# A change to a kernel

A Trainium2 kernel in raw Bass. Each change is traced through the code before it is run; then its result is given, and at the end why.

## The inputs

From the reference program:

~~~python
D_MODEL = 1024
BATCH = 1
SEQ = 256
DEPTH = 2
DN_ALPHA = (2.0 * DEPTH) ** 0.25
DN_BETA = (8.0 * DEPTH) ** -0.25
LN_EPS = 1e-5
NEG_INF = -1e30
D_FF = 256 * ((8 * D_MODEL // 3 + 255) // 256)
MACARON_WEIGHT = 0.5
CONV_CH = D_MODEL
CONV_WIDTH = 31
SSM_D_INNER = D_MODEL
SSM_HEAD_DIM = 64
SSM_HEADS = SSM_D_INNER // SSM_HEAD_DIM
SSM_GROUPS = 4
SSM_HEADS_PER_GROUP = SSM_HEADS // SSM_GROUPS
SSM_STATE = 128
SSM_CONV_WIDTH = 4
SSM_CHUNK = 256
SSM_CONV_DIM = SSM_D_INNER + 2 * SSM_GROUPS * SSM_STATE
NSA_HEAD_DIM = 64
NSA_HEADS = D_MODEL // NSA_HEAD_DIM
NSA_KV_HEADS = 4
NSA_GQA = NSA_HEADS // NSA_KV_HEADS
CMP_LEN = 32
CMP_STRIDE = 16
CMP_HIDDEN = 2 * NSA_HEAD_DIM
SEL_BLOCK = 64
N_SELECT = 16
WINDOW = 512
Q_BLOCK = 64
FORCED_SCORE = 1e4
ROPE_THETA = 10000.0
N_BRANCH = 3
A_IN = 2 * CONV_CH
B_IN = 2 * SSM_D_INNER + 2 * SSM_GROUPS * SSM_STATE + SSM_HEADS
C_IN = NSA_HEADS * NSA_HEAD_DIM + 6 * NSA_KV_HEADS * NSA_HEAD_DIM + 3 * NSA_HEADS
def setup_inputs(seed=0):
    out = dict(first_inputs(seed))
    for name, value in second_inputs(seed + 1).items():
        if name != "x":
            out[name + "_2"] = value
    return out
def setup_inputs(seed=0):
    import zlib
    import numpy as np
    out = dict(_drawn_inputs(seed))
    spreads = {}
    factors = {'ada_b': 8.0,
     'conv_a_b': 8.0,
     'norm_a_g': 8.0,
     'norm_a_b': 8.0,
     'ssm_conv_b': 8.0,
     'ssm_a_log': 2.668,
     'ssm_d': 6.433,
     'ssm_norm_w': 8.0,
     'cmp_pe_k': 8.0,
     'cmp_pe_v': 8.0,
     'cmp_k_w1': 8.0,
     'cmp_k_w2': 8.0,
     'cmp_v_w1': 4.925,
     'cmp_v_w2': 4.173,
     'norm_mix_2': 3.054,
     'att_q_norm_2': 8.0,
     'att_k_norm_2': 8.0,
     'att_sinks_2': 61.792,
     'm_head_norm_2': 7.019}
    for name, (base, spread) in spreads.items():
        noise = np.random.default_rng([zlib.crc32(name.encode()), seed]).standard_normal(out[name].shape)
        drawn = base * np.exp(spread * noise) if base else spread * noise
        out[name] = __import__('jax').numpy.asarray(drawn.astype(out[name].dtype))
    for name, factor in factors.items():
        out[name] = (out[name] * factor).astype(out[name].dtype)
    return out
~~~

## The kernel

This version passes the check below. Parts that the changes do not touch are left out, as marked.

~~~python
from contextlib import ExitStack
import numpy as np
import concourse.bass as bass
from concourse import mybir
F32 = mybir.dt.float32
F32R = mybir.dt.float32r
BF16 = mybir.dt.bfloat16
ALU = mybir.AluOpType
ACT = mybir.ActivationFunctionType
AX = mybir.AxisListType.X
P = 128
S = 256
D = 1024
ND = D // P
DEPTH = 2
RING = 9
# ... lines 17 to 83 left out
CON = offsets([("ident", 128), ("mean", 128), ("ones", 128), ("neg", 128), ("tri", 384), ("eps", 1), ("eps2", 1),
# ... lines 85 to 88 left out
def constants():
# ... lines 90 to 94 left out
    put(con, CON, "ident", np.eye(P, dtype=f))
    put(con, CON, "mean", np.full((P, P), 1.0 / D, f))
    put(con, CON, "ones", np.ones((P, P), f))
    put(con, CON, "neg", np.where(p[None, :] > p[:, None], NEG, 0.0))
    tri = (p[:, None] <= p[None, :]).astype(f)
    tri3 = np.concatenate([tri, np.ones((P, P), f), tri], 1)
# ... lines 101 to 137 left out
    ang = (np.arange(S, dtype=f)[:, None] * inv[None, :]).T
    cos, sin = np.ones((64, S), f), np.zeros((64, S), f)
    cos[0:8] = cos[8:16] = np.cos(ang)
    sin[0:8] = sin[8:16] = np.sin(ang)
    for name, tab, by in (("cosq", cos, 0.125), ("sinq", sin, 0.125), ("cosk", cos, 1.0), ("sink", sin, 1.0)):
        put(con2, CON2, name, np.tile(tab, (2, 1)) * f(by))
    put(con2, CON2, "tri8", tri3 * f(0.125))
    return con, con1, con2
# ... lines 146 to 152 stand in the diff
    def __init__(self, per_layer, landed, done, earlier=None):
        self.n, self.landed, self.done, self.earlier = per_layer, landed, done, earlier
    def landed_before(self, slot):
        return DEPTH * self.earlier.uses(slot) if self.earlier else 0
    def done_before(self):
        return DEPTH * self.earlier.n if self.earlier else 0
    def uses(self, slot):
        return (self.n - slot + RING - 1) // RING
# ... lines 161 to 166 left out
SIGNALS1 = dict(
    layer_done=1, par=16, umod=24, uhi=24, ulo=24, hi=6 * NF + MIX1, lo=4 * NF, lo_g=2 * NF + MIX1,
    normed=1, aside=16, back=16, silu=2 * NF, hid=2 * NF, hidhi=2 * NF, hidlo=2 * NF, scaled=24, resid=24, mu=4, cent=32,
# ... lines 170 to 173 left out
SIGNALS2 = dict(
# ... lines 175 to 177 left out
    umod=16, uhi=16, ulo=16, hi=2 * NF2 + MIX2, lo=NF2, lo_g=NF2 + MIX2, aside=16, back=16)
class Buffers:
    pass
def memory(nc, ctx):
# ... lines 182 to 196 left out
    eb = sb("eb", 2048)
# ... lines 198 to 214 left out
    m.con_of = lambda name, n=P, at=0: m.con[:, CON[name] + at:CON[name] + at + n]
    m.conb = sb("conb", max(CON1["all"], CON2["all"]))
    m.par = sb("par", PAR1["all"])
    m.cvec = sb("cvec", 16)
    m.mod = sb("mod", 72)
    m.sc1 = sb("sc1", 24)
    m.raw = sb("raw", 48)
    m.raw_moved = sb("raw_moved", 40)
# ... lines 223 to 229 stand in the diff
    m.hid, m.hidlo = tiles(pt[:, 768:1536], 3), tiles(ptr[:, 768:1536], 3)
    m.hidhi = tiles(ptr[:, 1536:2304], 3)
    m.apad = tiles(ap_[:], ND)
    m.merged = tiles(ap_[:, 0:ND * S], ND)
    m.ac = tiles(ac[:], ND)
    m.oT = m.ac
    m.xpad = tiles(xp[:], NXB)
# ... lines 237 to 245 left out
    m.kp = [eb[:, 0:960].rearrange("p (j c) -> p j c", j=16), eb[:, 1024:1984].rearrange("p (j c) -> p j c", j=16)]
# ... lines 247 to 275 left out
    m.mm = pt[:, 768:1536].rearrange("p (b t) -> p b t", b=2)
    m.e = eb[:].rearrange("p (b r k) -> p b r k", b=2, r=4)
    m.ptt = pt[:].rearrange("p (b k r q) -> p b k r q", b=4, k=2, r=4)
    m.qk_raw = [ac[:, i * 256:(i + 1) * 256] for i in range(5)]
    m.hsq = [eb[:, i * 256:(i + 1) * 256] for i in range(5)]
# ... lines 281 to 297 left out
    m.ps = ctx.enter_context(nc.psum_tensor("ps", [P, 8, 512], F32))
# ... lines 299 to 308 left out
def product3(mm, out, m, i, k, xh, xl, start, stop, cols=(0, P), **kw):
    a, b = k * P + cols[0], k * P + cols[1]
    hi, lo = high_of(m, i)[:, a:b], low_of(m, i)[:, a:b]
    mm(out, hi, xh, start=start, stop=False, **kw)
    mm(out, hi, xl, start=False, stop=False, **kw)
    return mm(out, lo, xh, start=False, stop=stop, **kw)
def product3_tokens(mm, out, m, i, k, xh, xl, start, stop, cols=(0, P)):
    a, b = k * P + cols[0], k * P + cols[1]
    hi, lo = high_of(m, i)[:, a:b], low_of(m, i)[:, a:b]
    mm(out, xh, hi, start=start, stop=False)
    mm(out, xl, hi, start=False, stop=False)
    return mm(out, xh, lo, start=False, stop=stop)
def two(ps, bank, a=0, n=256):
    return ps[:, bank, a:a + 2 * n].rearrange("p (n t) -> p n t", n=2)
def stream_weights(sp, m, source, stream):
    def load(l, i, rounds=0):
        src = source[bass.ds(l * stream.n + i + rounds * RING, 1)].rearrange("a p n -> (a p) n")
        at = (i % RING) * 1024
        sp.dma_start(m.ring[:, at:at + 1024], src).then_inc(stream.landed[i % RING], 16)
    whole = stream.n // RING
    with sp.Fori(0, DEPTH) as l:
        for s in range(RING):
            if stream.earlier:
                sp.wait_ge(stream.done, stream.earlier.done_value(DEPTH - 1, stream.earlier.last(s)))
            sp.wait_ge(stream.done, stream.done_value(l, stream.last(s) - stream.n))
            load(l, s)
        with sp.Fori(0, whole - 1) as it:
            for s in range(RING):
                sp.wait_ge(stream.done, stream.done_value(l, s, it))
                load(l, RING + s, it)
# ... lines 339 to 348 stand in the diff
    landed, done = stream.landed, stream.done
    mm = nc.tensor.matmul
    def layer(l):
        at = lambda name, k: l * SIGNALS1[name] + k
        landed_at = lambda i, rounds=0: stream.landed_value(l, i, rounds)
        done_at = lambda i, rounds=0: stream.done_value(l, i, rounds)
        c1 = lambda name, n=P, at=0: m.conb[:, CON1[name] + at:CON1[name] + at + n]
        def project(i, out):
# ... lines 357 to 362 left out
        def accumulate_ones(bank, src, signal, k0, ones):
            for n in range(ND):
                t.wait_ge(sem[signal], at(signal, k0 + n + 1))
                last = mm(ps[:, bank, 0:S], ones, src[:, n], start=n == 0, stop=n == ND - 1)
# ... lines 367 to 372 left out
        def ffn(q, cb, per):
# ... lines 374 to 386 left out
            def down(i, f, fk, rounds=0, last=False):
                t.wait_ge(sem["lo_g"], at("lo_g", q * (NF + MIX1) + fk + 1))
                t.wait_ge(sem["hidlo"], at("hidlo", q * NF + fk + 1))
                for n in range(ND):
                    x = product3(mm, ps[:, n // 2, (n % 2) * S:(n % 2 + 1) * S], m, i, n, m.hidhi[:, f % 3],
                                 m.hidlo[:, f % 3], start=False, stop=last, skip_group_check=True)
                x.then_inc(done, 1)
            up(cb, 0, 0)
# ... lines 395 to 402 stand in the diff
                down(cb + 3 * f + 1, f - 1, f - 1)
            down(cb + 65, 21, 21, last=True)
        ffn(0, C_FFN0, 3)
        layer_norm((0,), m.h, m.u, 4, 5, ("resid", 0))
        unit = lambda j: 4 + j % 4
        j = 0
        for n in range(8):
            if n >= 4:
# ... lines 411 to 463 left out
        def out_product(i, out, src):
            t.wait_ge(landed[i % RING], landed_at(i))
# ... lines 466 to 482 left out
        for b in range(2):
            t.wait_ge(sem["kpe"], at("kpe", b + 1))
            for c in range(2):
                i = C_CK + 2 * b + c
                t.wait_ge(landed[i % RING], landed_at(i))
# ... lines 488 to 511 left out
        ident16 = m.con[0:16, CON["ident"]:CON["ident"] + 16]
# ... lines 513 to 521 left out
        tri, ones = con("tri"), con("ones")
# ... lines 523 to 525 left out
        mm(ps[:, b, 16:32], ones, adt[0], start=True, stop=False)
# ... lines 527 to 530 left out
        for h in range(4):
# ... lines 532 to 540 left out
            for n in range(4):
                f = 4 * (h % 2) + n
                last = nc.tensor.transpose(ps[:, unit(j), n * P:(n + 1) * P],
                                           m.xc[:, f, (h // 2) * P:(h // 2 + 1) * P], con("ident"))
# ... lines 545 to 547 left out
            t.wait_ge(sem["mm"], at("mm", h + 1))
# ... lines 549 to 555 left out
        for g in range(4):
# ... lines 557 to 564 left out
            for r in range(4):
# ... lines 566 to 576 left out
                mm(ps[:, unit(j), 0:S], m.con[0:16, CON["ident"] + h:CON["ident"] + h + 1].to_broadcast([16, P]),
# ... lines 578 to 613 left out
        for k in range(2):
            t.wait_ge(sem["cmx"], at("cmx", 1))
            t.wait_ge(sem["cp"], at("cp", 2))
            for g in (2 * k, 2 * k + 1):
                for a in range(2):
                    last = nc.tensor.transpose(ps[:, unit(j), (g % 2) * S + a * P:(g % 2) * S + (a + 1) * P],
                                               m.pcmp[:, a, 4 * g:4 * g + 4].rearrange("p r n -> p (r n)"),
                                               con("ident"))
# ... lines 622 to 634 left out
        def turn(i):
# ... lines 636 to 639 left out
            for k in range(a + 1):
                for r in range(4):
                    last = nc.tensor.transpose(ps[:, 2 + k, r * P:(r + 1) * P], m.e[:, i % 2, r, k * P:(k + 1) * P],
                                               con("ident"))
# ... lines 644 to 690 left out
        for n in range(8):
            if n >= 4:
                t.wait_ge(sem["scaled"], at("scaled", 5 + n))
            t.wait_ge(landed[(C_WO + n) % RING], landed_at(C_WO + n))
            for k in range(ND):
                last = mm(ps[:, unit(j), 0:S], chunk_tile(m, C_WO + n, k), m.merged[:, k], start=k == 0, stop=k == 7)
            last.then_inc(done, 1)
            j += 1
        layer_norm((3,), m.h, m.u, 0, 1, ("resid", 8))
# ... lines 700 to 706 stand in the diff
    return (r % 2) * 2 + r // 2
# ... lines 708 to 714 stand in the diff
    def layer(l):
        at = lambda name, k: l * SIGNALS1[name] + k
        landed_at = lambda i, rounds=0: stream.landed_value(l, i, rounds)
        done_at = lambda i, rounds=0: stream.done_value(l, i, rounds)
        par = lambda name, at=0, n=1: m.par[:, PAR1[name] + at:PAR1[name] + at + n]
        gate = lambda i, n: m.mod[:, (3 * i + 2) * 8 + n:(3 * i + 2) * 8 + n + 1]
        bank = lambda j: 4 + j % 4
        a.wait_ge(sem["layer_done"], at("layer_done", 1))
        a.dma_start(m.par[:], par_source[bass.ds(l, 1)].rearrange("a p n -> (a p) n")).then_inc(sem["par"], 16)
        def high(i, rounds=0):
            act(high_of(m, i), chunk_of(m, i), ACT.Copy).then_inc(sem["hi"], 1)
        def first_highs(cb):
            for i in range(cb, cb + HIGH):
                a.wait_ge(landed[i % RING], landed_at(i))
                high(i)
        def high_u(i, dst):
            for n in range(ND):
                a.wait_ge(sem["umod"], at("umod", 8 * i + n + 1))
                act(dst[:, n], m.u[:, n], ACT.Copy).then_inc(sem["uhi"], 1)
        def later_high(i, rounds=0):
            a.wait_ge(landed[i % RING], landed_at(i, rounds))
            a.wait_ge(done, done_at(i - HIGH, rounds))
            high(i)
        def ffn(q, cb, per):
# ... lines 739 to 742 left out
            def hidden_high(f, fk):
                a.wait_ge(sem["hid"], at("hid", q * NF + fk + 1))
                act(m.hidhi[:, f % 3], m.hid[:, f % 3], ACT.Copy).then_inc(sem["hidhi"], 1)
# ... lines 746 to 749 left out
                later_high(i + 4, rounds)
                later_high(i + 5, rounds)
            later_high(cb + 3)
            silu(cb + 1, 0)
            later_high(cb + 4)
            hidden_high(0, 0)
            later_high(cb + 5)
# ... lines 757 to 762 stand in the diff
            hidden_high(21, 21)
            a.wait_ge(done, done_at(cb + 65))
            for n in range(ND):
                act(m.u[:, n], ps[:, n // 2, (n % 2) * S:(n % 2 + 1) * S], ACT.Identity, scale=gate(2 * q, n))\
                    .then_inc(sem["scaled"], 1)
        def squares(k, src, dst, signal, k0, var_bank):
            for n in range(ND):
# ... lines 770 to 778 left out
        a.dma_start(aside, m.h).then_inc(sem["aside"], 16)
        a.wait_ge(sem["aside"], at("aside", 16))
# ... lines 781 to 791 left out
        for n in range(8):
            later_high(C_XBC + 2 * n + 3)
            a.wait_ge(done, done_at(C_XBC + 2 * n + 1))
            act(m.xpad[:, 2 * n:2 * n + 2, TAPS_B - 1:], two(ps, bank(j)), ACT.Copy).then_inc(copied, 1)
# ... lines 796 to 808 left out
        for n in range(4):
            later_high(C_Q + 2 * n + 3)
            a.wait_ge(done, done_at(C_Q + 2 * n + 1))
            act(m.qr[:, 2 * n:2 * n + 2], two(ps, bank(j)), ACT.Copy, scale=0.125).then_inc(copied, 1)
            later_high(C_Q + 2 * n + 4)
            j += 1
        for b, dst in enumerate((m.kc, m.vc)):
            later_high(C_KC + 2 * b + 3)
            a.wait_ge(done, done_at(C_KC + 2 * b + 1))
            for par_ in range(2):
                for nxt in range(2):
                    last = act(dst[64 * nxt:64 * nxt + 64, par_::2, 0:S - nxt],
                               two(ps[64 * par_:64 * par_ + 64], bank(j))[:, :, nxt:S], ACT.Copy)
# ... lines 822 to 824 left out
        for b in range(2):
            later_high(C_KS + 2 * b + 3)
            a.wait_ge(done, done_at(C_KS + 2 * b + 1))
            act(m.kraw[:, b], two(ps, bank(j)), ACT.Copy).then_inc(copied, 1)
# ... lines 829 to 833 left out
        for b in range(2):
            later_high(C_VS + 2 * b + 3)
            a.wait_ge(done, done_at(C_VS + 2 * b + 1))
            act(m.vt[:, b], two(ps, bank(j)), ACT.Copy).then_inc(copied, 1)
# ... lines 838 to 845 left out
        for n in range(NXB):
            if n % 2 == 0:
                a.wait_ge(done, done_at(C_GA + n // 2))
                act(m.gate_a[:, n // 2], ps[:, 2 + n // 2 % 2, 0:S], ACT.Copy).then_inc(sem["gcopy"], 1)
# ... lines 850 to 862 left out
        act(m.kcr, ps[:, bank(j), 0:60], ACT.Copy).then_inc(sem["kcr"], 1)
# ... lines 864 to 874 left out
        act(m.nacs, ps[:, bank(j), 0:32], ACT.Copy, scale=-1.0)
        act(m.dtw[:, 2], ps[0:16, bank(j), S:2 * S], ACT.Copy).then_inc(sem["acsc"], 1)
        j += 5
        for h in range(16):
            a.wait_ge(sem["arg"], at("arg", h + 1))
            act(m.ee[:, h % 2], m.ee[:, h % 2], ACT.Exp).then_inc(sem["ee"], 1)
            if h % 2 == 1:
                a.wait_ge(done, done_at(gate_b(h // 2)))
                act(m.gate_b_raw[h // 2], ps[:, bank(j + 8 * (h // 4) + (3, 7)[h % 4 // 2]), 0:S], ACT.Copy)\
# ... lines 884 to 896 left out
        for k in range(2):
            a.wait_ge(sem["ct"], at("ct", k + 1))
            act(m.ptc[:, 2 * k:2 * k + 2], two(ps, bank(j)), ACT.Copy).then_inc(sem["ptc"], 1)
# ... lines 900 to 909 left out
        def turned(i):
# ... lines 911 to 914 left out
            act(m.ptt[:, i % 4, 0:k + 1].rearrange("p k r q -> p k (r q)"), ps[:, 2:3 + k, :], ACT.Copy)\
                .then_inc(sem["ptt"], 1)
        def heads_out(g):
            a.wait_ge(sem["pv"], at("pv", 2 * g + 2))
            act(m.oT[:, 2 * g:2 * g + 2], two(ps, 0), ACT.Copy).then_inc(sem["oc"], 1)
        exps(0)
        for i in range(16):
# ... lines 922 to 926 left out
            if i % 2 == 0:
                a.wait_ge(done, done_at(C_ATT + i))
                act(m.gate_c[:, i // 2], ps[:, 1, 0:S], ACT.Copy).then_inc(sem["gcopy"], 1)
                if i < 14:
                    later_high(C_ATT + 2 + i)
                else:
                    a.dma_start(m.h, aside).then_inc(sem["back"], 16)
# ... lines 934 to 936 left out
        j += 8
        for n in range(ND):
            a.wait_ge(done, done_at(C_WO + n))
            act(m.u[:, n], ps[:, bank(j), 0:S], ACT.Identity, scale=gate(1, n)).then_inc(sem["scaled"], 1)
            j += 1
        first_highs(C_FFN1)
        squares(3, m.h, m.u, "cent", 16, 1)
        ffn(1, C_FFN1, 6)
# ... lines 945 to 968 stand in the diff
    tt, ts, stt = nc.vector.tensor_tensor, nc.vector.tensor_scalar, nc.vector.scalar_tensor_tensor
    def layer(l):
        at = lambda name, k: l * SIGNALS1[name] + k
        landed_at = lambda i, rounds=0: stream.landed_value(l, i, rounds)
        done_at = lambda i, rounds=0: stream.done_value(l, i, rounds)
        par = lambda name, at=0, n=1: m.par[:, PAR1[name] + at:PAR1[name] + at + n]
        c1 = lambda name, n=P, at=0: m.conb[:, CON1[name] + at:CON1[name] + at + n]
        bank = lambda j: 4 + j % 4
# ... lines 977 to 980 left out
        def scale_and_gate(i):
            ts(m.sc1[:, 8 * i:8 * i + 8], m.mod[:, (3 * i + 1) * 8:(3 * i + 2) * 8], 1.0, None, ALU.add)
# ... lines 983 to 986 left out
        tt(m.mod[:, 0:24], m.raw[:, 24:48], par("ada_b", 0, 24), ALU.add)
# ... lines 988 to 990 left out
        def modulate(i):
            for n in range(ND):
                last = ts(m.u[:, n], m.h[:, n], m.sc1[:, 8 * i + n:8 * i + n + 1],
                          m.mod[:, 24 * i + n:24 * i + n + 1], ALU.mult, ALU.add)
# ... lines 995 to 999 left out
        def residual(k0):
            for n in range(ND):
                v.wait_ge(sem["scaled"], at("scaled", k0 + n + 1))
                stt(m.h[:, n], m.h[:, n], ALPHA, m.u[:, n], ALU.mult, ALU.add).then_inc(sem["resid"], 1)
# ... lines 1004 to 1011 left out
        def norm(i, at, bank_):
# ... lines 1013 to 1019 left out
            for n in range(ND):
                last = ts(m.h[:, n], m.h[:, n], par("ln_g", 8 * i + n), par("ln_b", 8 * i + n), ALU.mult, ALU.add)
# ... lines 1022 to 1026 left out
        def ffn(q, cb, per):
            low_u(2 * q, m.uhi_ffn)
            def hidden(f, fk):
                v.wait_ge(sem["silu"], at("silu", q * NF + fk + 1))
                tt(m.hid[:, f % 3], ps[:, 4 + f % 3, S:2 * S], m.silu[:, f % 3], ALU.mult)\
                    .then_inc(sem["hid"], 1)
            def hidden_low(f, fk):
                v.wait_ge(sem["hidhi"], at("hidhi", q * NF + fk + 1))
                tt(m.hidlo[:, f % 3], m.hid[:, f % 3], m.hidhi[:, f % 3], ALU.subtract)\
                    .then_inc(sem["hidlo"], 1)
            low(cb + 3, HIGHS * q + 4)
# ... lines 1038 to 1057 stand in the diff
                hidden_low(f, f)
                if f == 19:
                    low(cb + 3 * f + 5, HIGHS * q + 3 * f + 6)
            hidden(21, 21)
            hidden_low(21, 21)
            residual(16 * q)
        modulate(0)
        first_lows(0, C_FFN0)
        ffn(0, C_FFN0, 3)
        tt(m.mod[:, 24:72], m.raw[:], par("ada_b", 24, 48), ALU.add)
# ... lines 1068 to 1071 left out
        v.nop().then_inc(sem["normed"], 1)
# ... lines 1073 to 1082 left out
        def conv(dst, src, w, b, taps, lo, hi, signal, between=()):
            for k in range(taps):
                for n in range(lo, hi):
                    if k == 0:
                        ts(dst[:, n], src[:, n, 0:S], par(w, n * taps), par(b, n), ALU.mult, ALU.add)
                    else:
                        last = stt(dst[:, n], src[:, n, k:k + S], par(w, n * taps + k), dst[:, n], ALU.mult, ALU.add)
# ... lines 1090 to 1099 left out
        for b, (src, pe) in enumerate(((m.kc, "pek"), (m.vc, "pev"))):
            v.wait_ge(sem["copied"], at("copied", 18 + b))
            for q in range(16):
                last = ts(m.kp[b][:, q].rearrange("p (g n) -> p g n", g=4), src[:, :, 2 * q:2 * q + 225:16],
                          par(pe, q), None, ALU.add)
# ... lines 1105 to 1110 left out
        def both(t, n=2, k=S):
            return t.rearrange("p (a t) -> p a t", a=1).to_broadcast([P, n, k])
        cos, sin = c1("cos", S), c1("sin", S)
        for n in range(4):
# ... lines 1115 to 1119 left out
            tt(q, q, tmp, ALU.add).then_inc(sem["rope"], 1)
            j += 1
        for n in range(8):
# ... lines 1123 to 1127 left out
            tt(k, k, tmp, ALU.add).then_inc(sem["rope"], 1)
# ... lines 1129 to 1138 left out
        tt(m.kcmp, m.kcmp, tmp, ALU.add).then_inc(sem["kcmp"], 1)
# ... lines 1140 to 1150 left out
        tt(m.dtw[:, 3], m.dtw[:, 3], m.dtw[:, 0], ALU.add)
        v.drain()
        ts(m.dtw[:, 4], m.dtw[:, 3], m.aexp[0:16], -1.0, ALU.mult, ALU.mult).then_inc(sem["dtv"], 1)
        def add_branch(branch, n, y, chunk):
# ... lines 1155 to 1160 left out
            tt(m.merged[:, n], m.merged[:, n], g, ALU.add).then_inc(sem["outm"], 1)
# ... lines 1162 to 1171 left out
        for h in range(4):
            v.wait_ge(sem["xt"], at("xt", h + 1))
            a, o = h // 2, h % 2
            dt = m.dtt[:, 16 * a + 8 * o:16 * a + 8 * o + 8].rearrange("p (h d) -> p h d", d=1).to_broadcast([P, 8, 64])
# ... lines 1176 to 1178 left out
        def exponent(h, j):
# ... lines 1180 to 1185 left out
            ts(m.ee[:, h % 2, 0:S], ps[:, bank(j), 0:S], m.nacs[:, h:h + 1], 0.0, ALU.add, ALU.min)
            ts(m.ee[:, h % 2, S:S + P], ps[:, bank(j), P:S], m.nacs[:, 16 + h:17 + h], 0.0, ALU.add, ALU.min)\
# ... lines 1188 to 1198 left out
            tt(m.mm[:, h % 2], m.ee[:, h % 2], m.cbm[:, (h // 4) % 2], ALU.mult).then_inc(sem["mm"], 1)
            if h % 4 == 2:
                first_branch(4 + h // 4, C_SSM + 3 * (h // 4) + 1, bank(s_unit + 5))
        for n in range(ND):
            v.wait_ge(sem["yh"], at("yh", 4 * (n // 2) + 4))
            stt(m.yb[:, n], m.xc[:, n], par("dsk", n), ps[:, n // 2, (n % 2) * S:(n % 2 + 1) * S], ALU.mult, ALU.add)
# ... lines 1205 to 1212 left out
        wide = lambda t, n, k: t.rearrange("p (h d) -> p h d", d=1).to_broadcast([P, n, k])
        for a in range(2):
            v.wait_ge(sem["cs"], at("cs", a + 1))
            p = m.pcmp[:, a, :, 0:CMP]
            for odd in range(2):
                s = ps[:, bank(j + odd), 0:128].rearrange("p (h n) -> p h n", h=8)[:, :, 0:CMP]
                tt(p[:, odd::2], s, both(c1("cmask", CMP, 16 * a), 8, CMP), ALU.add)
# ... lines 1220 to 1224 left out
        for a in range(2):
            p, f = m.pcmp[:, a, :, 0:CMP], m.cst[:, 1, a]
            v.wait_ge(sem["cex"], at("cex", a + 1))
            nc.vector.tensor_reduce(f, p, AX, ALU.add)
# ... lines 1229 to 1238 left out
        def maxima(i):
# ... lines 1240 to 1243 left out
            tt(diag, diag, both(con("neg"), 4, P), ALU.add)
# ... lines 1245 to 1269 left out
            add_branch(2, n, ps[:, bank(j), 0:S], C_PC + n)
            j += 1
        v.wait_ge(sem["back"], at("back", 16))
        residual(8)
        norm(1, (2, 3), 0)
        modulate(2)
        ffn(1, C_FFN1, 6)
# ... lines 1277 to 1284 stand in the diff
def gpsimd1(nc, g, m, sem, stream, ada, ada_source):
    def load(group, k):
        g.dma_start(m.ada[k], ada_source[bass.ds(group * ND + k, 1)].rearrange("a p n -> (a p) n"))\
            .then_inc(ada.landed[k], 16)
    def load_later(group, k):
        g.wait_ge(ada.used, (group - 1) * ND + k + 1)
        load(group, k)
    for k in range(ND):
        g.dma_start(m.ada[k], ada_source[k]).then_inc(ada.landed[k], 16)
    for group in range(1, 3):
        for k in range(ND):
            g.wait_ge(ada.used, (group - 1) * ND + k + 1)
            g.dma_start(m.ada[k], ada_source[group * ND + k]).then_inc(ada.landed[k], 16)
    def layer(l):
# ... lines 1299 to 1302 left out
                .then_inc(sem["lo_g"], 1)
        i_of = lambda fk: 3 * fk + 5
        def ffn(q, cb, per):
            each = 8 // (2 * per // 3)
            g.wait_ge(sem["umod"], at("umod", 16 * q + 1))
            for k in range(ND):
                load_later(ada.group(l, q), k)
            low_down(cb + 4, q, 0)
            def steps(it, more):
                for j in range(per):
                    low_down(cb + 7 + 3 * j, q, per * it + 1 + j)
                    if more and j < 8 // each:
                        for k in range(each * j, each * j + each):
                            load_later(ada.group(l, q, it + 1), k)
            with g.Fori(0, 18 // per - 1) as it:
                steps(it, True)
            steps(18 // per - 1, False)
            for f in range(19, 21):
                low_down(cb + 3 * f + 4, q, f)
            g.wait_ge(sem["hi"], at("hi", (3 * NF + MIX1) * q + 3 * NF))
            nc.gpsimd.tensor_tensor(low_of(m, cb + 65), chunk_of(m, cb + 65), high_of(m, cb + 65),
                                    ALU.subtract).then_inc(sem["lo_g"], 1)
        ffn(0, C_FFN0, 3)
        split = [*range(C_MIX, C_CK), *(gate_b(n) for n in range(8)), *range(C_ATT, C_ATT + 16, 2)]
# ... lines 1327 to 1333 left out
def log1p(nc, v, y, z, z2, out, p):
    tt, ts, stt = nc.vector.tensor_tensor, nc.vector.tensor_scalar, nc.vector.scalar_tensor_tensor
    ts(z, y, 2.0, None, ALU.add)
# ... lines 1337 to 1345 left out
    for c in (13, 11, 9, 7, 5, 3):
        stt(p, p, 1.0 / c, z2, ALU.add, ALU.mult)
        v.drain()
    stt(out, p, 1.0, z, ALU.add, ALU.mult)
# ... lines 1350 to 1352 left out
def tensor2(nc, t, m, sem, stream):
    ps, con = m.ps, m.con_of
    landed, done = stream.landed, stream.done
    mm = nc.tensor.matmul
    def layer(l):
        at = lambda name, k: l * SIGNALS2[name] + k
        landed_at = lambda i, rounds=0: stream.landed_value(l, i, rounds)
        done_at = lambda i, rounds=0: stream.done_value(l, i, rounds)
# ... lines 1361 to 1441 left out
        for a in range(2):
            last = mm(ps[:, unit(j), 4 * a:4 * a + 4], m.ow[:, 3, a * P:(a + 1) * P],
                      m.con[0:4, CON["ident"]:CON["ident"] + 4], start=True, stop=True)
# ... lines 1445 to 1454 left out
        def turn(i):
# ... lines 1456 to 1458 left out
            for k in range(i % 2 + 1):
                for r in range(4):
                    last = nc.tensor.transpose(ps[:, 2 + k, r * P:(r + 1) * P], m.e[:, i % 2, r, k * P:(k + 1) * P],
                                               con("ident"))
# ... lines 1463 to 1487 left out
        def head_out(h):
            t.wait_ge(sem["mm"], at("mm", h + 1))
            for a, lhs in enumerate((m.vm, None)):
                o = ps[:, h, a * S:(a + 1) * S]
                left = lambda s: con("ones") if lhs is None else m.vm[:, s, h * P:(h + 1) * P]
# ... lines 1493 to 1495 left out
        for h in range(4):
# ... lines 1497 to 1505 left out
            mm(ps[:, unit(j), :], m.con[0:4, CON["ident"] + h:CON["ident"] + h + 1].to_broadcast([4, P]),
# ... lines 1507 to 1519 left out
        for b, src in enumerate((m.att, m.hm)):
            for q in range(4):
# ... lines 1522 to 1529 left out
                t.wait_ge(landed[i % RING], landed_at(i))
# ... lines 1531 to 1537 left out
        for q in range(4):
            for c in range(2):
                i = E_OUT + 2 * q + c
                t.wait_ge(landed[i % RING], landed_at(i))
# ... lines 1542 to 1558 left out
        def down(i, f, fk, last=False):
# ... lines 1560 to 1566 left out
        with t.Fori(0, 3) as it:
            for q in range(9):
                up(E_FFN + 1 + 2 * q, 1 + q, 9 * it + 1 + q)
                down(E_FFN + 2 + 2 * q, q, 9 * it + q)
# ... lines 1571 to 1576 left out
def scalar2(nc, a, m, sem, stream, par_source, aside):
    ps, con = m.ps, m.con_of
    landed, done = stream.landed, stream.done
    act = nc.scalar.activation
    def layer(l):
        at = lambda name, k: l * SIGNALS2[name] + k
        landed_at = lambda i, rounds=0: stream.landed_value(l, i, rounds)
        done_at = lambda i, rounds=0: stream.done_value(l, i, rounds)
        par = lambda name, at=0, n=1: m.par[:, PAR2[name] + at:PAR2[name] + at + n]
        bank = lambda j: 4 + j % 4
        a.wait_ge(sem["layer_done"], at("layer_done", 1))
        a.dma_start(m.par[:, 0:PAR2["all"]], par_source[bass.ds(l, 1)].rearrange("a p n -> (a p) n"))\
            .then_inc(sem["par"], 16)
        a.dma_start(aside, m.h).then_inc(sem["aside"], 16)
        def high(i):
            act(high_of(m, i), chunk_of(m, i), ACT.Copy).then_inc(sem["hi"], 1)
        def later_high(i, rounds=0):
            a.wait_ge(landed[i % RING], landed_at(i, rounds))
# ... lines 1595 to 1603 left out
        def high_u(i, dst):
            for n in range(ND):
                a.wait_ge(sem["umod"], at("umod", 8 * i + n + 1))
                act(dst[:, n], m.u[:, n], ACT.Copy).then_inc(sem["uhi"], 1)
        for i in range(HIGH):
            a.wait_ge(landed[i % RING], landed_at(i))
            high(i)
        rms(0)
        a.wait_ge(sem["aside"], at("aside", 16))
# ... lines 1613 to 1616 left out
        for n in range(3):
# ... lines 1618 to 1620 left out
            for c in range(2 if n < 2 else 1):
                act(m.qk_raw[2 * n + c], ps[:, bank(j), c * S:(c + 1) * S], ACT.Copy)
# ... lines 1623 to 1627 left out
        act(m.va, two(ps, bank(j), 0, P), ACT.Copy).then_inc(copied, 1)
# ... lines 1629 to 1635 left out
        for i, dst in ((E_QM, m.qm), (E_KM, m.km)):
            later_high(i + 3)
            a.wait_ge(done, done_at(i + 1))
            act(dst, two(ps, bank(j)), ACT.Copy).then_inc(copied, 1)
            later_high(i + 4)
            j += 1
        for q in range(2):
            later_high(E_VM + 2 * q + 3)
            a.wait_ge(done, done_at(E_VM + 2 * q + 1))
            act(m.vm[:, :, q * S:(q + 1) * S], two(ps, bank(j)), ACT.Copy).then_inc(copied, 1)
# ... lines 1646 to 1656 left out
        def gate_copy(k):
# ... lines 1658 to 1660 left out
            act(m.gate2[:, 2 * k:2 * k + 2], two(ps, k % 4), ACT.Copy).then_inc(sem["gcopy"], 1)
            if k < 6:
                later_high(E_GATE + 2 * k + 4)
            if k == 7:
                a.dma_start(m.h, aside).then_inc(sem["back"], 16)
# ... lines 1666 to 1674 left out
        act(m.ka, two(ps, bank(j)), ACT.Copy).then_inc(sem["dupc"], 1)
# ... lines 1676 to 1685 left out
        def turned(i):
            a.wait_ge(sem["tr"], at("tr", i + 1))
            k = i % 2
            act(m.ptt[:, i, 0:k + 1].rearrange("p k r q -> p k (r q)"), ps[:, 2:3 + k, :], ACT.Copy)\
                .then_inc(sem["ptt"], 1)
        def heads_out(g):
            a.wait_ge(sem["pv"], at("pv", 2 * g + 2))
            act(m.att[:, 2 * g:2 * g + 2], two(ps, g), ACT.Copy).then_inc(sem["oc"], 1)
# ... lines 1694 to 1723 left out
        for i in range(E_FFN, E_FFN + HIGH):
            a.wait_ge(landed[i % RING], landed_at(i))
# ... lines 1726 to 1731 left out
        def hidden_high(f, fk):
            a.wait_ge(sem["hid"], at("hid", fk + 1))
            act(m.hidhi[:, f % 3], m.hid[:, f % 3], ACT.Copy).then_inc(sem["hidhi"], 1)
# ... lines 1735 to 1742 left out
        with a.Fori(0, 3) as it:
            for q in range(9):
                step(E_FFN + 1 + 2 * q, 1 + q, 9 * it + 1 + q, 2 * it)
# ... lines 1746 to 1751 left out
def vector2(nc, v, m, sem, stream):
    ps, con = m.ps, m.con_of
    landed, done = stream.landed, stream.done
    tt, ts, stt = nc.vector.tensor_tensor, nc.vector.tensor_scalar, nc.vector.scalar_tensor_tensor
    def layer(l):
        at = lambda name, k: l * SIGNALS2[name] + k
        landed_at = lambda i, rounds=0: stream.landed_value(l, i, rounds)
        done_at = lambda i, rounds=0: stream.done_value(l, i, rounds)
        par = lambda name, at=0, n=1: m.par[:, PAR2[name] + at:PAR2[name] + at + n]
        c2 = lambda name, n=P, at=0: m.conb[:, CON2[name] + at:CON2[name] + at + n]
        bank = lambda j: 4 + j % 4
# ... lines 1763 to 1783 left out
        for n in range(5):
# ... lines 1785 to 1790 left out
            tt(dst, dst, m.tmp[n % 2], ALU.add).then_inc(sem["rope"], 1)
# ... lines 1792 to 1798 left out
        nc.vector.tensor_tensor_scan(w(2), w(7), w(1), 0.0, ALU.mult, ALU.add)
# ... lines 1800 to 1810 left out
        def maxima(i):
# ... lines 1812 to 1815 left out
            mask = lambda t: t.rearrange("p (a t) -> p a t", a=1).to_broadcast([P, 4, P])
            tt(s[:, :, a * P:(a + 1) * P], s[:, :, a * P:(a + 1) * P], mask(con("neg")), ALU.add)
            if a == 1:
                tt(s[:, :, 0:P], s[:, :, 0:P], mask(c2("band")), ALU.add)
# ... lines 1820 to 1827 left out
            v.nop().then_inc(sem["nmx"], 1)
        def weights(i):
            f = m.fac[:, i % 2]
            v.wait_ge(sem["ex"], at("ex", i + 1))
            tt(f, m.sums[:, i % 2], m.esink[:, i % 2], ALU.add)
# ... lines 1833 to 1853 left out
        for h in range(4):
# ... lines 1855 to 1858 left out
            ts(m.ee[:, h % 2, 0:S], ps[:, b, 0:S], m.rt[:, 0, h:h + 1], 0.0, ALU.add, ALU.min)
            ts(m.ee[:, h % 2, S:S + P], ps[:, b, P:S], m.rt[:, 1, h:h + 1], 0.0, ALU.add, ALU.min)\
# ... lines 1861 to 1865 left out
            tt(m.mm[:, h % 2], m.ee[:, h % 2], m.qkm[:, h % 2], ALU.mult).then_inc(sem["mm"], 1)
# ... lines 1867 to 1878 left out
        for b in range(2):
            for q in range(4):
# ... lines 1881 to 1886 left out
                else:
                    tt(g, y, g, ALU.mult)
                    v.drain()
                    last = tt(out, out, g, ALU.add)
# ... lines 1891 to 1893 left out
        for q in range(4):
            v.wait_ge(done, done_at(E_OUT + 2 * q + 1))
            tt(m.h[:, 2 * q:2 * q + 2], two(ps, bank(j)), m.h[:, 2 * q:2 * q + 2], ALU.add)\
# ... lines 1897 to 1919 left out
        with v.Fori(0, 3) as it:
            for q in range(9):
                step(1 + q, 9 * it + 1 + q)
# ... lines 1923 to 1925 left out
        for q in range(4):
            tt(m.h[:, 2 * q:2 * q + 2], two(ps, q), m.h[:, 2 * q:2 * q + 2], ALU.add).then_inc(sem["xres"], 1)
        v.drain()
        v.nop().then_inc(sem["layer_done"], 1)
    with v.Fori(0, DEPTH) as l:
        layer(l)
def gpsimd2(nc, g, m, sem):
    def layer(l):
# ... lines 1934 to 1943 left out
        with g.Fori(0, 3) as it:
            for q in range(9):
                low_down(E_FFN + 4 + 2 * q, 2 * (9 * it + 1 + q) + 3)
# ... lines 1947 to 1951 left out
def build(nc, x, c, con, con1, con2, stream1, ada_w, stream2, par1, par2, aside, out):
    with ExitStack() as ctx:
        m = memory(nc, ctx)
        sem = lambda name: ctx.enter_context(nc.semaphore(name))
        sem1 = {name: sem("a_" + name) for name in SIGNALS1}
        first = Stream(N1, [sem(f"landed{s}") for s in range(RING)], sem("done"))
        sem2 = {name: sem("b_" + name) for name in SIGNALS2}
        second = Stream(N2, first.landed, first.done, first)
        ada = Modulation(sem)
        inputs, ready, silu_c, stored, con_b = sem("inputs"), sem("ready"), sem("silu_c"), sem("stored"), sem("con_b")
        block = ctx.enter_context(nc.Block())
        @block.sync
        def _(sp):
            sp.dma_start(m.cvec[:, 8:16], c).then_inc(inputs, 16)
# ... lines 1966 to 1968 left out
            sp.wait_ge(ada.used, 12)
            stream_weights(sp, m, stream1, first)
            stream_weights(sp, m, stream2, second)
            sp.wait_ge(sem2["layer_done"], 1 + DEPTH)
            sp.dma_start(out, m.h).then_inc(stored, 16)
            sp.wait_ge(stored, 16)
        @block.tensor
# ... lines 1976 to 1981 stand in the diff
            tensor2(nc, t, m, sem2, second)
        @block.scalar
# ... lines 1984 to 1990 stand in the diff
        @block.vector
        def _(v):
            nc.vector.memset(m.zero[:], 0.0)
            nc.vector.memset(m.gr, 0.0)
# ... lines 1995 to 2001 stand in the diff
            nc.vector.memset(m.ow[:, 7], 1.0)
            v.drain()
            v.nop().then_inc(sem2["layer_done"], 1)
            vector2(nc, v, m, sem2, second)
        @block.gpsimd
        def _(g):
            gpsimd1(nc, g, m, sem1, first, ada, ada_w)
            gpsimd2(nc, g, m, sem2)
# ... lines 2010 to 2014 left out
def columns(v):
# ... lines 2016 to 2024 left out
def pack1(i):
    streams, pars = [], []
    for l in range(DEPTH):
# ... lines 2028 to 2052 left out
        put("ada_b", columns(i["ada_b"][l]))
        put("ln_g", columns(i["ln_g"][l].reshape(-1)))
        put("ln_b", columns(i["ln_b"][l].reshape(-1)))
        put("aw", i["conv_a_w"][l].reshape(TAPS_A, ND, P).transpose(2, 1, 0).reshape(P, -1))
        put("ab", columns(i["conv_a_b"][l]))
        put("ag", columns(i["norm_a_g"][l]))
        put("abb", columns(i["norm_a_b"][l]))
        put("xw", i["ssm_conv_w"][l].reshape(TAPS_B, NXB, P).transpose(2, 1, 0).reshape(P, -1))
        put("xb", columns(i["ssm_conv_b"][l]))
        put("nw", columns(i["ssm_norm_w"][l]))
        put("dsk", columns(np.repeat(i["ssm_d"][l], 64)))
# ... lines 2064 to 2077 left out
def pack2(i):
    i = {k[:-2]: v for k, v in i.items() if k.endswith("_2")}
    streams, pars = [], []
    for l in range(DEPTH):
# ... lines 2082 to 2098 left out
        put("nmix", columns(i["norm_mix"][l]))
        put("nffn", columns(i["norm_ffn"][l]))
# ... lines 2101 to 2106 left out
        put("hn", columns(i["m_head_norm"][l]))
        pars.append(p)
    return np.concatenate(streams), np.stack(pars)
def kernel(**inputs):
# ... lines 2111 to 2114 left out
    stream1, par1 = pack1(i)
    stream2, par2 = pack2(i)
    arrays = {
        "x_t": np.ascontiguousarray(i["x"][0].T.reshape(ND, P, S).transpose(1, 0, 2)),
        "c_t": np.ascontiguousarray(columns(i["c"][0])),
        "con": con, "con1": con1, "con2": con2,
        "stream1": stream1, "ada": pack_modulation(i), "stream2": stream2, "par1": par1, "par2": par2,
# ... lines 2122 to 2125 left out
    aside = nc.dram_tensor("h_aside", (P, ND, S), F32, kind="Internal").ap()
    build(nc, *args, aside, out)
    got = run_bass_kernel_spmd(nc, [{k + "_dram": a for k, a in arrays.items()}], core_ids=[0]).results[0]["out_t"]
    return np.ascontiguousarray(np.asarray(got).transpose(2, 1, 0)).reshape(1, S, D)
~~~

## The check

Each version is built for the chip and then run in the instruction-level simulator with its race detector on. The run must end, and the outputs must be finite and agree with the reference within bounds. A version can fail by a data race, a semaphore race, a deadlock, NaN or inf, wrong values, a read of memory that it has not written, or a refusal by the build. The simulator fills memory that was never written with NaN and refuses most reads of bytes that still belong to an earlier tile.

## Change 1, to the kernel above

~~~diff
--- before.py
+++ after.py
@@ -146,7 +146,8 @@
 class Modulation:
     def __init__(self, sem):
         self.landed = [sem(f"ada_landed{k}") for k in range(ND)]
-        self.used, self.summed, self.columns = sem("ada_used"), sem("ada_summed"), sem("ada_columns")
+        self.used, self.rows, self.columns, self.kept = (sem("ada_used"), sem("ada_rows"), sem("ada_columns"),
+                                                         sem("ada_kept"))
     def group(self, l, q, it=0):
         return l * 9 + 3 + 6 * q + it
 class Stream:
@@ -223,7 +224,7 @@
     m.zero = sb("zero", 512, BF16)
     m.eb, m.pt = eb, pt
     m.ada = [buf[:, k * 1024:(k + 1) * 1024] for buf, n in ((xc, 4), (z, 2), (qr, 2)) for k in range(n)]
-    m.ada_acc = eb[:, 0:1024]
+    m.ada_rows = eb[:, 0:S]
     m.uhi_ffn = tiles(acr[:], ND)
     m.sq = tiles(eb[:], ND)
     m.silu = tiles(pt[:, 0:768], 3)
@@ -339,10 +340,20 @@
         for i in range(whole * RING, stream.n):
             sp.wait_ge(stream.done, stream.done_value(l, i - RING))
             load(l, i)
-def column_sums(t, mm, m, ada, g):
-    t.wait_ge(ada.summed, g + 1)
+def modulation_rows(t, mm, m, ada, g):
+    for k in range(ND):
+        t.wait_ge(ada.landed[k], 16 * (g + 1))
+        c = m.cvec[:, k:k + 1].to_broadcast([P, 32])
+        for j in range(4):
+            last = mm(m.ps[32 * j:32 * j + 32, 7, 0:S], c, m.ada[k][:, j * S:(j + 1) * S], start=k == 0, stop=k == ND - 1)
+        last.then_inc(ada.used, 1)
+def modulation_columns(t, mm, m, ada, g):
+    t.wait_ge(ada.rows, g + 1)
+    t.wait_ge(ada.kept, g)
     for j in range(8):
-        last = mm(m.ps[:, 7, j:j + 1], m.ada_acc[:, j * P:(j + 1) * P], m.con_of("ones", 1), start=True, stop=True)
+        q = 32 * (j // 2)
+        last = mm(m.ps[:, 7, S + j:S + j + 1], m.ada_rows[:, (j % 2) * P:(j % 2 + 1) * P], m.con_of("ident", 1, q),
+                  start=True, stop=True)
     last.then_inc(ada.columns, 1)
 def tensor1(nc, t, m, sem, stream, ada):
     ps, con = m.ps, m.con_of
@@ -395,8 +406,10 @@
             with t.Fori(0, 18 // per) as it:
                 for j in range(per):
                     up(cb + 2 + 3 * j, 1 + j, per * it + 1 + j)
+                    if j == per - 2:
+                        modulation_rows(t, mm, m, ada, ada.group(l, q, it))
                     if j == per - 1:
-                        column_sums(t, mm, m, ada, ada.group(l, q, it))
+                        modulation_columns(t, mm, m, ada, ada.group(l, q, it))
                     down(cb + 4 + 3 * j, j, per * it + j)
             for f in range(19, NF):
                 up(cb + 3 * f - 1, f, f)
@@ -700,7 +713,8 @@
         ffn(1, C_FFN1, 6)
         layer_norm((4,), m.h, m.u, 4, 5, ("resid", 16))
     for g in range(3):
-        column_sums(t, mm, m, ada, g)
+        modulation_rows(t, mm, m, ada, g)
+        modulation_columns(t, mm, m, ada, g)
     with t.Fori(0, DEPTH) as l:
         layer(l)
 def place_of(r):
@@ -708,7 +722,10 @@
 def score_view(ps, i, a):
     b = 4 + 2 * (i % 2)
     return ps[:, b:b + 2, :].rearrange("p b (r k) -> p (b r) k", r=2)[:, :, 0:P * (a + 1)]
-def scalar1(nc, a, m, sem, stream, par_source, aside):
+def copy_rows(nc, a, m, ada, g):
+    a.wait_ge(ada.used, ND * g + ND)
+    nc.scalar.activation(m.ada_rows, m.ps[:, 7, 0:S], ACT.Copy).then_inc(ada.rows, 1)
+def scalar1(nc, a, m, sem, stream, ada, par_source, aside):
     ps, con = m.ps, m.con_of
     landed, done = stream.landed, stream.done
     act = nc.scalar.activation
@@ -757,6 +774,8 @@
             with a.Fori(0, 18 // per) as it:
                 for j in range(per):
                     step(cb + 3 + 3 * j, 1 + j, per * it + 1 + j, it * (per // 3))
+                    if j == per - 2:
+                        copy_rows(nc, a, m, ada, ada.group(l, q, it))
             for f in range(19, 21):
                 step(cb + 3 * f, f, f)
             silu(cb + 63, 21)
@@ -945,24 +964,14 @@
         squares(4, m.h, m.u, "cent", 24, 5)
     with a.Fori(0, DEPTH) as l:
         layer(l)
-def add_modulation(nc, v, m, ada, g, k):
-    v.wait_ge(ada.landed[k], 16 * (g + 1))
-    c = m.cvec[:, k:k + 1]
-    if k == 0:
-        last = nc.vector.tensor_scalar(m.ada_acc, m.ada[k], c, None, ALU.mult)
-    else:
-        last = nc.vector.scalar_tensor_tensor(m.ada_acc, m.ada[k], c, m.ada_acc, ALU.mult, ALU.add)
-    last.then_inc(ada.used, 1)
-    v.drain()
-    if k == ND - 1:
-        v.nop().then_inc(ada.summed, 1)
 def keep_columns(nc, v, m, ada, g):
     v.wait_ge(ada.columns, g + 1)
     nc.vector.tensor_copy(m.raw_moved[:], m.raw[:, 8:48])
     v.drain()
     nc.vector.tensor_copy(m.raw[:, 0:40], m.raw_moved[:])
-    nc.vector.tensor_copy(m.raw[:, 40:48], m.ps[:, 7, 0:8])
+    nc.vector.tensor_copy(m.raw[:, 40:48], m.ps[:, 7, S:S + 8])
     v.drain()
+    v.nop().then_inc(ada.kept, 1)
 def vector1(nc, v, m, sem, stream, ada):
     ps, con = m.ps, m.con_of
     landed, done = stream.landed, stream.done
@@ -1038,20 +1047,15 @@
             hidden(0, 0)
             hidden_low(0, 0)
             low(cb + 5, HIGHS * q + 6)
-            each = 8 // (2 * per // 3)
             with v.Fori(0, 18 // per) as it:
-                g = ada.group(l, q, it)
                 for j in range(per):
                     i, f, fk = cb + 3 + 3 * j, 1 + j, per * it + 1 + j
                     hidden(f, fk)
                     low(i + 3, HIGHS * q + 3 * fk + 4)
                     hidden_low(f, fk)
-                    if j < 8 // each:
-                        for k in range(each * j, each * j + each):
-                            add_modulation(nc, v, m, ada, g, k)
                     low(i + 5, HIGHS * q + 3 * fk + 6)
                     if j == per - 1:
-                        keep_columns(nc, v, m, ada, g)
+                        keep_columns(nc, v, m, ada, ada.group(l, q, it))
             for f in range(19, 21):
                 hidden(f, f)
                 low(cb + 3 * f + 3, HIGHS * q + 3 * f + 4)
@@ -1277,8 +1281,6 @@
         last = norm(2, (3, 4), 4)
         v.nop().then_inc(sem["layer_done"], 1)
     for g in range(3):
-        for k in range(ND):
-            add_modulation(nc, v, m, ada, g, k)
         keep_columns(nc, v, m, ada, g)
     with v.Fori(0, DEPTH) as l:
         layer(l)
@@ -1976,6 +1978,7 @@
         def _(t):
             t.wait_ge(inputs, 64)
             t.wait_ge(ready, 2)
+            t.wait_ge(silu_c, 1)
             t.nop().then_inc(first.done, RING)
             tensor1(nc, t, m, sem1, first, ada)
             t.wait_ge(con_b, 16)
@@ -1984,7 +1987,9 @@
         def _(a):
             a.wait_ge(inputs, 64)
             nc.scalar.activation(m.cvec[:, 0:8], m.cvec[:, 8:16], ACT.Silu).then_inc(silu_c, 1)
-            scalar1(nc, a, m, sem1, first, par1, aside)
+            for g in range(3):
+                copy_rows(nc, a, m, ada, g)
+            scalar1(nc, a, m, sem1, first, ada, par1, aside)
             a.dma_start(m.conb[:, 0:CON2["all"]], con2).then_inc(con_b, 16)
             a.wait_ge(con_b, 16)
             scalar2(nc, a, m, sem2, second, par2, aside)
@@ -1995,7 +2000,6 @@
             nc.vector.memset(m.raw[:], 0.0)
             nc.vector.memset(m.vb, 0.0).then_inc(ready, 2)
             v.wait_ge(inputs, 64)
-            v.wait_ge(silu_c, 1)
             v.nop().then_inc(sem1["layer_done"], 1)
             vector1(nc, v, m, sem1, first, ada)
             v.wait_ge(con_b, 16)
~~~

### Trace

1. Hunks in order.
 - `Modulation`: `summed` goes; `rows` and `kept` come.
 - `m.ada_acc` (eb, 1024 columns) becomes `m.ada_rows` (eb, 256 columns).
 - `column_sums` splits into `modulation_rows` (PE, bank 7 columns 0:256, four 32-partition strips, increments `used`) and `modulation_columns` (PE, bank 7 columns 256:264).
 - `tensor1` loop: rows at `j == per - 2`, columns at `j == per - 1`. The prologue calls both for g = 0, 1, 2.
 - `copy_rows` on ACT: bank 7 to `ada_rows`, in the prologue and at `j == per - 2`.
 - Vector: `add_modulation` goes; `keep_columns` reads `S:S + 8` and increments `kept`.
 - `build`: the `silu_c` wait moves from Vector to PE; `scalar1` gains `ada`.
 - `gpsimd1`, which loads `m.ada` against `ada.used`, has no hunk.

2. Arithmetic of the rows. For each k, `c = m.cvec[:, k:k + 1].to_broadcast([P, 32])` is stationary and `m.ada[k][:, j * S:(j + 1) * S]` is moving, so strip j holds 32 copies of sums 256j to 256j+255. The column step takes `ada_rows[:, (j % 2) * P:...]` against identity column `q = 32 * (j // 2)`: j=0 gives row 0, cols 0:128; j=5 gives row 64, cols 128:256; j=7 gives row 96, cols 128:256. These are outputs 0, 640 and 896, which is right.

3. Accumulation bits. Four groups are open in bank 7 at once, each with `start=k == 0`. Do they clear each other? The Trainium skill's PSUM page makes the cleared region the bank times the 32-partition quadrants written, and each strip is one quadrant, so they do not. Output starts 0, 32, 64, 96 are column-tile positions. Columns use `start=True` after the rows group has stopped. PE reads SBUF and writes PSUM; ACT reads PSUM and writes fp32 SBUF. Operands are legal.

4. First readers. `m.cvec[:, 0:8]` is written by ACT with `silu_c`, and PE now has `t.wait_ge(silu_c, 1)`. The removed Vector wait only served `add_modulation`. All 128 partitions of `ada_rows` are written, because the four strips cover 0:128 before `used` reaches 8g+8. `wait_ge(ada.rows, g + 1)` orders ACT's copy before PE's read. The next copy of `ada_rows` waits on `used` from later matmuls, and MATMULs complete in program order, so it comes after `modulation_columns(g)`.

5. Bank 7 between groups. `modulation_rows(g + 1)` waits only on `ada.landed[k]`, not on `kept`. In the prologue, landed for group 1 follows `used` from rows(0), so is rows(1) ordered after `keep_columns(0)` reading `m.ps[:, 7, S:S + 8]`? No chain is printed: `t.wait_ge(ada.kept, g)` stands only in the columns function, after the rows. Bytes are disjoint (0:256 against 256:264), but the bank and quadrants are the same, and the PSUM page calls that a collision for a PE write against a Vector read. This is an open hazard that depends on timing: rows(1) also needs its DMA to land.

6. The same pair inside the loop. With per=3, rows at j=1 of trip `it` follow `up(cb + 5 + 9it)`, whose second tile seems to be cb+6+9it. Its low part is Vector's `low(i + 3, ...)` at j=0 of that trip, after `keep_columns` of the previous trip. The body of `up` is left out, so this ordering is likely rather than shown. The prologue hazard remains either way.

7. Now the loader, whose waits depended on the removed block. `load_later(group, k)` waits `ada.used >= (group - 1) * ND + k + 1`, so loading group g+1 needs the rows of group g to have consumed tile k. Formerly Vector incremented `used` at `if j < 8 // each`, the same j at which gpsimd refills. Now `used` rises only at PE's `j == per - 2`. Does gpsimd, waiting early in the trip, withhold something PE needs to get there?

8. per=3, `ffn(0, C_FFN0, 3)`: each = 8 // 2 = 4, refills at j=0 and j=1. Before the loop `low_down(cb + 4, q, 0)` runs; at j=0 `low_down(cb + 7, q, 1)`, then gpsimd stops on tile 0's `used`. PE: up j=0, down j=0 (needs the low of cb+4, present), up j=1, rows at j=1. `used` rises and gpsimd goes on. down j=1 needs cb+7, present. No cycle in a first, middle or last trip, since each trip has the same offsets.

9. per=6, `ffn(1, C_FFN1, 6)`: each = 8 // (2 * 6 // 3) = 2, refills at j=0 to 3. For l=0, q=1, it=0 the group is 0 + 3 + 6 + 0 = 9; the refill is group 10. gpsimd before the loop: loads group 9 (needs `used` up to 72, all of group 8, consumed in ffn 0), then `low_down(cb + 4, 1, 0)`. At j=0: `low_down(cb + 7, 1, 1)`, then `load_later(10, 0)` waits `used >= 9 * 8 + 0 + 1 = 73`. `more` is True, since the Fori covers trips 0 and 1.

10. Who brings `used` to 73? Only `modulation_rows` of group 9, at PE's j == 4. PE on the way: down at j=0 waits `at("lo_g", q * (NF + MIX1) + fk + 1)`, fk=0, count 1, present. down at j=1 needs count 2, present from cb+7. down at j=2 needs count 3, for tile cb+10. That comes from `low_down(cb + 7 + 3 * j, ...)` with j=1, which sits behind the blocked wait on gpsimd's queue.

11. Can another engine supply the third `lo_g`? The FFN's increments are 1 + 18 + 2 + 1 = 22 on gpsimd, equal to NF, as f runs 0 to 21 and SIGNALS1 counts `lo_g=2 * NF + MIX1`. Vector's FFN `low` calls take other tile numbers (cb+3, cb+5, cb+6, cb+8 and on). So nothing else fills it: PE waits on gpsimd at j=2, gpsimd waits on PE's j=4. The cycle closes whatever the timing.

12. ACT side. `copy_rows` follows `step` at j=per-2, and the columns wait follows `up` at j=per-1. `step` is partly left out; nothing printed makes a second cycle.

13. Weighing. The missing order on bank 7 in the prologue (step 5) is earlier, but touches disjoint columns and needs an actual overlap, so it is possible rather than certain. The cycle in the second FFN of layer 0 (steps 9 to 11) holds on every schedule. The forecast is a hang: PE waiting for `lo_g` and gpsimd for `ada.used` at 73, with a bank conflict as the alternative.

Verdict before the run: it deadlocks (chance of passing: 3 in 100).

### Result

The version failed with a data race.

~~~text
PsumBankConflict: PSUM bank conflict (core 0): DVE READ(ps) and the earlier PE WRITE(ps) both use PSUM bank 7, partitions 0-31, and nothing orders them: the earlier instruction is PE instruction #49 and engine DVE is only synchronized with PE instructions through #40.
Prior Instruction I-630 :  PE Matmult wait:S[ada_landed2]>=32 out=[dt.float32@ps_set+3584:[[4096, 32], [1, 256]]] in=[dt.float32@xc_set+2048:[[4096, 128], [1, 256]], dt.float32@cvec_set+2:[[16, 128], [0, 32]]] start_tensor_calc=False stop_tensor_calc=False tile_size=(128, 32) tile_position=(0, 0) 
Current Instruction I-11402 : DVE TensorCopy out=[dt.float32@raw_set+40:[[48, 128], [1, 8]]] in=[dt.float32@ps_set+3840:[[4096, 128], [1, 8]]] 
~~~

## Trying a fix

Step 5: the prior write I-630 is group 1's k=2 matmul, PE #49 on bank 7; the DVE read of column 3840 is keep_columns(0), synchronized only through PE #40. The `kept` wait must precede the rows. Steps 9 to 11 also stand: refills must leave the third `lo_g` unblocked.

~~~diff
--- before.py
+++ after.py
@@ -342,4 +342,5 @@
             load(l, i)
 def modulation_rows(t, mm, m, ada, g):
+    t.wait_ge(ada.kept, g)
     for k in range(ND):
         t.wait_ge(ada.landed[k], 16 * (g + 1))
@@ -350,5 +351,4 @@
 def modulation_columns(t, mm, m, ada, g):
     t.wait_ge(ada.rows, g + 1)
-    t.wait_ge(ada.kept, g)
     for j in range(8):
         q = 32 * (j // 2)
@@ -1314,6 +1314,6 @@
                 for j in range(per):
                     low_down(cb + 7 + 3 * j, q, per * it + 1 + j)
-                    if more and j < 8 // each:
-                        for k in range(each * j, each * j + each):
+                    if more and j >= per - 8 // each:
+                        for k in range(each * (j - per) + 8, each * (j - per) + 8 + each):
                             load_later(ada.group(l, q, it + 1), k)
             with g.Fori(0, 18 // per - 1) as it:
~~~

Each rows group now starts after the previous `keep_columns`, so bank 7 passes PE, ACT, PE, DVE in turn. With per=6 the refills stand at j=2 to 5: `low_down` at j=2 gives the fourth `lo_g`, which is all PE needs before its rows at j=4. With per=3 they stand at j=1 and 2. All eight tiles are still loaded. The remaining risk is a cycle or a reuse of `eb` or bank 7 in left-out lines. Chance of passing: 82 in 100.

The patched version passed the check.

The run confirms that the patched version builds, ends, shows no race and gives right values; it was not run on a chip. The patch cures the bank fault. It gives up the overlap of the next rows with Vector's `keep_columns`, and refills start later in a trip. No run tested the refill hunk alone, so its need rests on steps 9 to 11. That no left-out line forms another cycle was a guess, which the pass bears out.

## Why change 1 failed

The deciding rule, in the Trainium skill's PSUM page, is ordering by bank and quadrant, whatever the columns. Before the change, Vector issued `add_modulation` for the next group after `keep_columns`, so `ada.summed` protected the bank. By that page an overlap on a chip raises `PSUM_COLLISION` and mostly gives the reader wrong data, so a run on a chip could give wrong values (not run).

The trace in hindsight. Step 5 found the very pair, then called it "an open hazard that depends on timing". Step 13 went wrong: it ranked it as "possible rather than certain" because it "touches disjoint columns and needs an actual overlap". That assumed the check needs overlap. The stated check runs the simulator "with its race detector on" and fails a version for "a data race"; the message's ground is that "nothing orders them", not an overlap in time. Step 5 had already said disjoint columns do not help. The loop `for g in range(3):` runs before `layer(l)`, so this fault is also met long before the second FFN.

The deadlock of steps 9 to 11 stands on the printed code, but the failing run stopped before it could show.

To carry over. When a PSUM bank gains a second user in other columns, check that its first write, not a later one, waits for the other engine's last read of that bank and quadrant. A missing order found in a prologue outranks a certain hang in a later loop when the check runs a race detector.
